# A change to a kernel

A Trainium2 kernel in raw Bass. Each change is traced through the code before it is run; then its result is given, and at the end why.

## The inputs

From the reference program:

~~~python
D_MODEL = 1024
BATCH = 1
SEQ = 256
DEPTH = 2
N_A_LAYERS = DEPTH // 2
N_B_LAYERS = DEPTH - N_A_LAYERS
EPS = 1e-6
PLE_DIM = 256
D_FF = ((8 * D_MODEL // 3 + 255) // 256) * 256
A_KEY_DIM = 128
A_HEADS = D_MODEL // A_KEY_DIM
A_VAL_DIM = D_MODEL // A_HEADS
A_WIDTH = A_HEADS * A_KEY_DIM
A_CHUNK = 64
B_HEADS = 16
B_NOPE = 128
B_ROPE = 64
B_VDIM = 128
B_Q_LORA = 512
B_KV_LORA = 256
Q_BLOCK = 128
ROPE_THETA = 10000.0
HEAD_DIM = 64
SB_HEADS = 8
MOBA_HEADS = 8
SB_WIDTH = SB_HEADS * HEAD_DIM
MOBA_WIDTH = MOBA_HEADS * HEAD_DIM
SB_Q_BLOCK = 128
MOBA_BLOCK = 256
MOBA_TOPK = 3
MOBA_Q_CHUNK = 128
ROPE_THETA_2 = 500000.0
ROPE_DIM = HEAD_DIM // 4
D_FF_2 = -(-8 * D_MODEL // (3 * 256)) * 256
DEEPNORM_ALPHA = (2 * DEPTH) ** 0.25
DEEPNORM_BETA = (8 * DEPTH) ** -0.25
LN_EPS = 1e-5
IN_COLS = 3 * SB_WIDTH + 3 * MOBA_WIDTH + 2 * D_MODEL
_drawn_inputs = setup_inputs
def setup_inputs(seed=0):
    out = dict(first_inputs(seed))
    for name, value in second_inputs(seed + 1).items():
        if name != "x":
            out[name + "_2"] = value
    return out
def setup_inputs(seed=0):
    import zlib
    import numpy as np
    out = dict(_drawn_inputs(seed))
    spreads = {}
    factors = {'a_out_gain': 5.269,
     'kv_norm_in': 8.0,
     'kv_latent_norm': 8.0,
     'b_q_norm': 8.0,
     'final_norm': 2.798}
    for name, (base, spread) in spreads.items():
        noise = np.random.default_rng([zlib.crc32(name.encode()), seed]).standard_normal(out[name].shape)
        drawn = base * np.exp(spread * noise) if base else spread * noise
        out[name] = __import__('jax').numpy.asarray(drawn.astype(out[name].dtype))
    for name, factor in factors.items():
        out[name] = (out[name] * factor).astype(out[name].dtype)
    return out
~~~

## The kernel

This version passes the check below. Parts that the changes do not touch are left out, as marked.

~~~python
from contextlib import ExitStack, contextmanager
import numpy as np
import concourse.bass as bass
from concourse import mybir
F32 = mybir.dt.float32
F32R = mybir.dt.float32r
I32 = mybir.dt.int32
U32 = mybir.dt.uint32
ALU = mybir.AluOpType
ACT = mybir.ActivationFunctionType
AX = mybir.AxisListType
P = 128
S = 256
TB = S // P
D = 1024
KD = D // P
DFF = 2816
FC = 256
NFF = DFF // FC
PLE = 256
SLOT = 2048
RING = 3
A_HEADS, A_DIM = 8, 128
# ... lines 24 to 26 left out
C_HEADS, C_DIM = 8, 64
# ... lines 28 to 30 left out
SEG = P + S
TWO_PI = 2 * np.pi
PI_HI = 6.28125
PI_MID = float(np.float32(int((TWO_PI - PI_HI) * 2 ** 21) / 2 ** 21))
# ... lines 35 to 47 left out
for _name, _w in [("identity", P), ("rotate_mla", P), ("rotate_moba", P), ("causal", SEG), ("strict", SEG),
                  ("later", P), ("ones", S), ("levels", LEVELS * P), ("restart", S), ("moba_cos", S),
# ... lines 50 to 53 left out
def constants():
    c = np.zeros((P, N_CONST), np.float32)
    def put(name, a):
        at, w = CONST_AT[name]
        c[:, at:at + w] = a
    i = np.arange(P)
    put("identity", np.eye(P))
    def rotation(group, half):
        r = np.zeros((P, P))
        for g in range(0, P, group):
            for j in range(half):
                r[g + half + j, g + j] = -1.0
                r[g + j, g + half + j] = 1.0
        return r
    put("rotate_mla", rotation(B_ROPE, B_ROPE // 2))
# ... lines 69 to 76 stand in the diff
    for level in range(LEVELS - 1):
        m = 1 << level
        same = (i[:, None] // (2 * m)) == (i[None, :] // (2 * m))
        levels.append(same & (i[:, None] % (2 * m) < m) & (i[None, :] % (2 * m) >= m))
    put("levels", np.concatenate(levels, 1))
    put("restart", (np.arange(S) % 64 != 0).astype(np.float32)[None])
    pos = np.arange(S, dtype=np.float32)
    rope = C_DIM // 4
    freq = (np.float32(500000.0) ** (-np.arange(0, rope, 2, dtype=np.float32) / np.float32(rope))).astype(np.float32)
    ang = pos[None, :] * freq[:, None]
    cos, sin = np.ones((C_DIM, S), np.float32), np.zeros((C_DIM, S), np.float32)
    for h in (0, rope // 2):
        cos[h:h + rope // 2], sin[h:h + rope // 2] = np.cos(ang), np.sin(ang)
    put("moba_cos", np.tile(cos, (2, 1)))
    put("moba_sin", np.tile(sin, (2, 1)))
    e = np.arange(0, B_ROPE, 2, dtype=np.float32) / np.float32(B_ROPE)
    inv = (np.float32(1.0) / np.float32(10000.0) ** e).astype(np.float32)
    put("inv_freq", np.tile(inv, P // len(inv))[:, None])
# ... lines 95 to 105 left out
def unit_sizes():
    ffn = [SLOT] * (3 * NFF)
    for layer in range(2):
# ... lines 109 to 116 left out
        if layer == 0:
            yield from (SLOT, KD * P)
# ... lines 119 to 123 left out
UNITS = list(unit_sizes())
def stream(w):
# ... lines 126 to 137 left out
    def close(a, blocks):
        for k in range(0, blocks, 2):
            yield cut(a, k, 2, (0, D))
# ... lines 141 to 180 left out
        self.sems, self.n, self.rate, self.i = sems, {k: -v for k, v in behind.items()}, None, None
# ... lines 182 to 188 left out
        before, unit, units = dict(self.n), self.n.get("unit", 0), rate.get("unit", 0)
# ... lines 190 to 197 left out
    def repeat(self, engine, body, start, end, peel_last=False):
        before = dict(self.n)
# ... lines 200 to 208 left out
        before = dict(self.n)
# ... lines 210 to 214 left out
        for h in range(n - 2, n):
            body(h)
SIGNALS = """
landed0 landed1 landed2 hi_ready lo_ready unit_done
# ... lines 219 to 231 stand in the diff
          final_norm, ln_mix_g_2, ln_mix_b_2, ln_ffn_g_2, ln_ffn_b_2, weights, const, out, stop_after=None):
    ctx = ExitStack()
    with ctx:
        def sb(name, shape, dt=F32):
            return ctx.enter_context(nc.sbuf_tensor(name, shape, dt))
        raw = sb("raw", [P, RING, SLOT])
        w_hi = sb("w_hi", [P, RING, SLOT], F32R)
        w_lo = sb("w_lo", [P, RING, SLOT], F32R)
        res = sb("res", [P, TB, D])
        tok = sb("tok", [P, TB, D])
        fT_hi = sb("fT_hi", [P, KD, S], F32R)
# ... lines 243 to 248 stand in the diff
        silu = sb("silu", [P, TB, FC])
        hid = sb("hid", [P, TB, FC])
        p_sb = sb("p_sb", [P, 2, TB, PLE])
        kc = sb("kc", [P, N_CONST])
# ... lines 253 to 257 left out
        stat = sb("stat", [P, 16])
        eps_sb = sb("eps_sb", [P, 8])
# ... lines 260 to 273 left out
        soft, keep = [flat[:, i * 2 * SEG:(i + 1) * 2 * SEG].rearrange("p (h n) -> p h n", h=2) for i in range(2)]
# ... lines 275 to 277 left out
        sc, prob, probT = sb("sc", [P, 2, SEG]), sb("prob", [P, 2, SEG]), sb("probT", [P, 2, SEG])
        acc = ctx.enter_context(nc.psum_tensor("acc", [P, 4, 512], F32))
        wk = ctx.enter_context(nc.psum_tensor("wk", [P, 4, 512], F32))
        sems = {name: ctx.enter_context(nc.semaphore(name)) for name in SIGNALS}
        def kcol(name):
            at, w = CONST_AT[name]
            return kc[:, at:at + w]
        ident = kcol("identity")
# ... lines 286 to 289 left out
        def tile2(a):
            return a.unsqueeze(1).to_broadcast([P, 2, a.shape[-1]])
        def network(e):
            e.setup()
            for layer in range(2):
                e.norm("rms", True)
                e.ffn(0, first=layer == 0)
# ... lines 297 to 318 left out
            for layer in range(2):
# ... lines 320 to 322 left out
                    return
                e.branch("moba", layer)
                e.merge(layer)
                e.norm("layer", True)
# ... lines 327 to 333 stand in the diff
        block = ctx.enter_context(nc.Block())
        @block.sync
        def _(sp):
            at = Follow(sems, lo_ready=RING)
            def unit():
                u = at.n.get("unit", 0)
                at.n["unit"] = u + 1
                slot, n = u % RING, UNITS[u]
# ... lines 342 to 345 left out
                sp.dma_start(raw[:, slot, 0:n], weights[bass.ds(start, P * n)].rearrange("(p n) -> p n", p=P))\
                    .then_inc(sems[f"landed{slot}"], 16)
# ... lines 348 to 350 left out
            def mixer(heads):
                units(2)
                at.pipeline(sp, lambda h: units(2 * (not is_at(h, heads - 1)) + (not is_at(h, 0))), heads)
                unit()
            def rows(n):
# ... lines 356 to 366 left out
                for dst, src in pairs:
                    sp.dma_start(dst[:, n % 2, :], src.rearrange("(o d) -> o d", o=1).to_broadcast([P, D]))\
# ... lines 369 to 423 left out
        def _(pe):
            at = Follow(sems)
            def next_unit():
                slot = at.n.get("unit", 0) % RING
                at.n["unit"] = at.n.get("unit", 0) + 1
                pe.wait_ge(*at("hi_ready"))
                pe.wait_ge(*at("lo_ready"))
                return slot
            def product(o, lhs, rhs, start, stop):
                nc.tensor.matmul(o, lhs[0], rhs[0], start=start, stop=False, skip_group_check=True)
                nc.tensor.matmul(o, lhs[0], rhs[1], start=False, stop=False, skip_group_check=True)
                return nc.tensor.matmul(o, lhs[1], rhs[0], start=False, stop=stop, skip_group_check=True)
            def whole(o, lhs, rhs, start, stop):
                return nc.tensor.matmul(o, lhs, rhs, start=start, stop=stop, skip_group_check=True)
            def wt(slot, shape):
                k, n = shape
                return [t[:, slot, 0:k * n].rearrange("p (k n) -> p k n", k=k) for t in (w_hi, w_lo)]
            def done(ins):
                ins.then_inc(sems["unit_done"], 1)
            def late_setup():
                pe.wait_ge(*at("const_landed", 16))
                pe.wait_ge(*at("gains_landed", 16 * len(GAIN_ROWS)))
                nc.tensor.transpose(wk[:, 3, 0:N_GAINS], gain_rows[:, :], ident[0:N_GAINS, 0:N_GAINS])\
                    .then_inc(sems["gains_turned"], 1)
            def turn(src, nf, banks, n_ready=2):
                pe.wait_ge(*at("tokens_ready", n_ready))
                for b in range(nf // 2):
                    for f in range(2):
                        for tb in range(TB):
                            c = (2 * b + f) * P
                            last = nc.tensor.transpose(wk[:, banks[b], f * S + tb * P:f * S + (tb + 1) * P],
                                                       src[:, tb, c:c + P], ident)
                    last.then_inc(sems["turned"], 1)
                pe.wait_ge(*at("features_hi", nf // 2))
                pe.wait_ge(*at("features_lo", nf // 2))
            def turn_block(tb):
                pe.wait_ge(*at("tokens_ready"))
# ... lines 461 to 467 stand in the diff
                pe.wait_ge(*at("features_hi", 2))
                pe.wait_ge(*at("features_lo", 2))
            normed = [tok]
            def norm(kind, before_ffn=False):
# ... lines 472 to 476 left out
                normed[0] = tok if kind == "rms" else res
                turn_block(0)
                turned_out()
# ... lines 480 to 493 stand in the diff
                                       start=first and k == 0, stop=True)
                    if final and (k, tb) == (nk - 1, 0):
                        last.then_inc(sems["sums_ready"], 1)
                done(last)
            def whole_width(dst, lhs, k0, first, last_unit):
                w = wt(next_unit(), (2, D))
                order = [(k, tb) for tb in range(TB) for k in range(2)] if last_unit else \
                    [(k, tb) for k in range(2) for tb in range(TB)]
                for k, tb in order:
                    for half in range(2):
                        last = product(dst(tb, half), [t[:, k0 + k, tb * P:(tb + 1) * P] for t in lhs],
                                       [t[:, k, half * 512:(half + 1) * 512] for t in w],
                                       start=first and k == 0, stop=last_unit and k == 1)
                    if last_unit and (k, tb) == (1, 0):
# ... lines 508 to 557 stand in the diff
                        last = product(wk[:, 0, c * S:(c + 1) * S], [t[:, k, c * P:(c + 1) * P] for t in head_w[0]],
                                       [t[:, k, :] for t in (fT_hi, fT_lo)], start=k == 0, stop=k == KD - 1)
                    return last
                def token_major():
                    w = wt(next_unit(), (KD, 2 * P))
                    for tb in range(TB):
                        for k in range(KD):
                            last = product(wk[:, 1, tb * S:(tb + 1) * S],
                                           [t[:, k, tb * P:(tb + 1) * P] for t in (fT_hi, fT_lo)],
                                           [t[:, k, :] for t in w], start=k == 0, stop=k == KD - 1)
                    done(last)
                def level_scores(r):
                    for i in range(2):
                        n = 2 * r + i
                        for tb in range(TB):
                            c = slice(tb * P, (tb + 1) * P)
# ... lines 574 to 578 left out
                def body(h):
                    more = not is_at(h, A_HEADS - 1)
                    if not is_at(h, 0):
                        closing = next_unit()
                    if more:
                        head_w[0] = wt(next_unit(), (KD, 2 * P))
# ... lines 585 to 588 left out
                    if not is_at(h, 0):
                        pe.wait_ge(*at("hidden_hi"))
                        pe.wait_ge(*at("hidden_lo"))
# ... lines 592 to 615 left out
                    last.then_inc(sems["hidden_turned"], 1)
# ... lines 617 to 622 left out
                pe.wait_ge(*at("hidden_hi"))
                pe.wait_ge(*at("hidden_lo"))
# ... lines 625 to 638 left out
            def latent():
# ... lines 640 to 652 left out
                whole(wk[:, 1, S:2 * S], kcol("rotate_mla"), kr_raw[:, :], True, True).then_inc(sems["kr_rotated"], 1)
# ... lines 654 to 664 left out
            def mla():
# ... lines 666 to 701 left out
                def body(j):
                    more = not is_at(j, B_HEADS // 2 - 1)
                    pe.wait_ge(*at("kn_ready"))
                    if not is_at(j, 0):
                        pe.wait_ge(*at("hidden_hi"))
                        pe.wait_ge(*at("hidden_lo"))
                    for h in range(2):
                        for tb in range(TB):
                            nk = (tb + 1) * P
# ... lines 711 to 735 left out
                pe.wait_ge(*at("hidden_hi"))
                pe.wait_ge(*at("hidden_lo"))
                close(2, False, final=True)
            def branch(kind, layer):
# ... lines 740 to 759 left out
                def close_before(j):
                    pe.wait_ge(*at("hidden_hi"))
                    pe.wait_ge(*at("hidden_lo"))
# ... lines 763 to 765 left out
                def body_sb(j):
                    more = not is_at(j, C_HEADS // 2 - 1)
                    pe.wait_ge(*at("qk_ready", 3))
# ... lines 769 to 771 left out
                    last.then_inc(sems["z_done"], 1)
# ... lines 773 to 776 left out
                    pe.wait_ge(*at("keep_ready"))
# ... lines 778 to 781 left out
                    last.then_inc(sems["suffix_done"], 1)
# ... lines 783 to 785 left out
                    pe.wait_ge(*at("weight_ready"))
# ... lines 787 to 791 left out
                def body_moba(j):
                    more = not is_at(j, C_HEADS // 2 - 1)
                    pe.wait_ge(*at("qk_roped", 3))
                    for h in range(2):
                        for tb in range(TB):
                            nk = (tb + 1) * P
# ... lines 798 to 838 left out
        def _(act):
            at = Follow(sems)
            total = n_units[0]
            def seq(ins):
                ins.then_inc(sems["act_step"], 1)
                act.wait_ge(*at("act_step"))
            def split():
                n = at.n.get("unit", 0)
                if n >= total:
                    return
                at.n["unit"] = n + 1
                slot, size = n % RING, UNITS[n]
                act.wait_ge(*at(f"landed{slot}", 16))
                act.copy(w_hi[:, slot, 0:size], raw[:, slot, 0:size]).then_inc(sems["hi_ready"], 1)
            def unit_done():
                act.wait_ge(*at("unit_done"))
# ... lines 855 to 861 left out
            def late_setup():
                act.wait_ge(*at("gains_turned"))
                act.copy(gains[:, :], wk[:, 3, 0:N_GAINS]).then_inc(sems["gains_ready"], 1)
                act.wait_ge(*at("bounds_in_ready"))
                act.activation(lower[:, 0:2, :], lower[:, 0:2, :], ACT.Exp).then_inc(sems["bounds_exp"], 1)
# ... lines 867 to 869 left out
            def deviation(n, eps):
                act.wait_ge(*at("square_ready"))
                act.activation(stat[:, 2:2 + n], stat[:, 0:n], ACT.Sqrt, bias=eps_sb[:, eps:eps + 1])\
                    .then_inc(sems["deviation_ready"], 1)
            def turn(nf, banks, hi, name=None, c0=0):
                for b in range(nf // 2):
                    act.wait_ge(*at("turned"))
                    if name is None:
                        act.copy(hi[:, 2 * b:2 * b + 2, :], wk[:, banks[b], :].rearrange("p (f n) -> p f n", f=2))\
                            .then_inc(sems["features_hi"], 1)
                        continue
                    for f in range(2):
                        last = upper(hi[:, 2 * b + f, :], wk[:, banks[b], f * S:(f + 1) * S],
# ... lines 883 to 885 left out
            def norm(kind, before_ffn=False):
# ... lines 887 to 889 left out
                seq(act.activation(stat[:, 15:16], eps_sb[:, 2:3], ACT.Sqrt))
                for tb in range(TB):
                    act.wait_ge(*at("res_ready"))
                    if kind.startswith("rms"):
                        seq(act.activation(gate_sb[:, tb, :], res[:, tb, :], ACT.Square, scale=D ** -0.5,
                                           accum_out=stat[:, tb:tb + 1]))
                        act.activation(stat[:, 2 + tb:3 + tb], stat[:, tb:tb + 1], ACT.Sqrt, bias=eps_sb[:, 0:1])\
                            .then_inc(sems["root_ready"], 1)
                    else:
                        act.activation(stat[:, 2 + tb:3 + tb], mv[:, tb, 1:2], ACT.Sqrt, bias=eps_sb[:, 1:2])\
                            .then_inc(sems["root_ready"], 1)
                    if kind == "layer_last":
                        continue
# ... lines 903 to 909 stand in the diff
                if closed[0] or at.n["norm"] == 1:
                    split()
                closed[0] = False
            def hidden(src, nk=2, scale=None):
                upper(hT_hi[:, 0:nk, :], src.rearrange("p (f n) -> p f n", f=nk), scale)\
# ... lines 915 to 944 stand in the diff
                    act.wait_ge(*at("forget_done"))
                    act.activation(f_sb[:, 0, :], wk[:, 0, S:2 * S], ACT.Sigmoid).then_inc(sems["sigmoids_ready"], 1)
                    act.activation(f_sb[:, 1, :], wk[:, 0, S:2 * S], ACT.Sigmoid, scale=-1.0)\
                        .then_inc(sems["sigmoids_ready"], 1)
                def logarithms():
                    act.wait_ge(*at("forget_ready"))
                    act.activation(lg_sb[:, :], f_sb[:, 0, :], ACT.Ln).then_inc(sems["log_ready"], 1)
                def queries():
                    unit_done()
                    act.activation(q_sb[:, 0, :], wk[:, 0, 0:S], ACT.Copy, scale=A_DIM ** -0.5)\
                        .then_inc(sems["q_ready"], 1)
                    split()
                def decays():
                    for n in range(0, LEVELS, 4):
                        act.wait_ge(*at("decay_in_ready"))
                        act.activation(levels[:, n:n + 4, :], levels[:, n:n + 4, :], ACT.Exp)\
                            .then_inc(sems["decay_ready"], 1)
                def inputs():
                    unit_done()
                    act.copy(v_sb[:, :, 0:P], wk[:, 1, :].rearrange("p (t n) -> p t n", t=TB)[:, :, 0:P])\
# ... lines 965 to 969 left out
                def body(h):
                    more = not is_at(h, A_HEADS - 1)
# ... lines 972 to 974 left out
                    act.copy(cross[:, :], wk[:, 1, 0:P]).then_inc(sems["cross_ready"], 1)
                    if more:
                        logarithms()
                    if not is_at(h, 0):
# ... lines 979 to 983 left out
                    for tb in range(TB):
                        last = act.activation(rot1[:, tb, 0:P], wk[:, 2, tb * P:(tb + 1) * P], ACT.Square,
                                              scale=A_DIM ** -0.5, accum_out=stat[:, tb:tb + 1])
# ... lines 987 to 993 left out
                    act.wait_ge(*at("hidden_turned"))
# ... lines 995 to 1005 left out
            def ple(layer):
                act.wait_ge(*at("p_turned"))
                act.copy(pT_hi[:, :, :], wk[:, 2, :].rearrange("p (f n) -> p f n", f=2)).then_inc(sems["p_hi"], 1)
# ... lines 1009 to 1016 left out
            def latent():
# ... lines 1018 to 1020 left out
                act.copy(kr_raw[:, :], wk[:, 1, 0:S]).then_inc(sems["kr_raw_ready"], 1)
# ... lines 1022 to 1024 left out
            def softmax(scale):
                act.wait_ge(*at("max_ready"))
                for h in range(2):
                    for seg, (a, b) in enumerate(((0, P), (P, SEG))):
                        c = 2 * seg + h
                        last = act.activation(prob[:, h, a:b], sc[:, h, a:b], ACT.Exp, bias=stat[:, 4 + c:5 + c],
                                              scale=scale, accum_out=stat[:, 8 + c:9 + c])
                last.then_inc(sems["exp_ready"], 1)
            def first_probs():
                act.wait_ge(*at("probs_turned"))
                act.copy(probT[:, 0, :], wk[:, 2, 0:SEG]).then_inc(sems["probsT0_ready"], 1)
                at("probs_turned")
            def mla():
# ... lines 1038 to 1043 left out
                def queries():
                    unit_done()
                    act.copy(qr_sb[:, :], wk[:, 1, 0:S]).then_inc(sems["qr_raw_ready"], 1)
                    act.copy(q_sb[:, :, :], wk[:, 0, :].rearrange("p (h n) -> p h n", h=2))\
                        .then_inc(sems["qn_ready"], 1)
                def keys():
                    act.wait_ge(*at("kn_done"))
                    act.copy(k_sb[:, :, :], wk[:, 0, :].rearrange("p (h n) -> p h n", h=2))\
                        .then_inc(sems["kn_ready"], 1)
                def body(j):
                    more = not is_at(j, B_HEADS // 2 - 1)
                    softmax((B_NOPE + B_ROPE) ** -0.5)
                    if not is_at(j, 0):
# ... lines 1057 to 1065 left out
                    hidden(wk[:, 2, :])
# ... lines 1067 to 1076 left out
            def branch(kind, layer):
                scale = C_DIM ** -0.5
                def queries_keys():
                    unit_done()
                    if kind == "moba":
                        act.copy(rot1[:, :, :], wk[:, 0, :].rearrange("p (a n) -> p a n", a=2))\
                            .then_inc(sems["qr_raw_ready"], 1)
                        return
                    act.copy(q_sb[:, 0, :], wk[:, 0, 0:S]).then_inc(sems["qk_ready"], 1)
                    for h in range(2):
                        r = slice(h * C_DIM, (h + 1) * C_DIM)
# ... lines 1088 to 1098 stand in the diff
                    if more:
# ... lines 1100 to 1106 stand in the diff
                    act.wait_ge(*at("attn_done"))
                    hidden(wk[:, 1, S:2 * S], 1)
                def body_moba(j):
                    more = not is_at(j, C_HEADS // 2 - 1)
                    softmax(scale)
                    if not is_at(j, 0):
# ... lines 1113 to 1122 left out
                    hidden(wk[:, 1, S:2 * S], 1)
# ... lines 1124 to 1132 left out
                if kind == "sb":
                    for b in range(4):
                        act.copy(gate_sb[:, b // 2, (b % 2) * 512:(b % 2 + 1) * 512], acc[:, b, :])\
                            .then_inc(sems["branch_ready"], 1)
            def merge(layer):
# ... lines 1138 to 1148 left out
                turn(KD, (0, 1, 2, 3), fT_hi)
# ... lines 1150 to 1161 left out
        def _(dve):
            at = Follow(sems)
            total = n_units[0]
            def seq(ins):
                ins.then_inc(sems["dve_step"], 1)
                dve.wait_ge(*at("dve_step"))
            def split():
                n = at.n.get("unit", 0)
                if n >= total:
                    return
                at.n["unit"] = n + 1
                slot, size = n % RING, UNITS[n]
                dve.wait_ge(*at("hi_ready"))
                dve.tensor_tensor(w_lo[:, slot, 0:size], raw[:, slot, 0:size], w_hi[:, slot, 0:size].bitcast(F32),
                                  ALU.subtract)\
                    .then_inc(sems["lo_ready"], 1)
            def unit_done():
                dve.wait_ge(*at("unit_done"))
            def lower_part(lo, src, hi, scale=None):
                hi = hi.bitcast(F32)
                if scale is None:
                    return dve.tensor_tensor(lo, src, hi, ALU.subtract)
                return dve.scalar_tensor_tensor(lo, src, scale, hi, ALU.mult, ALU.subtract)
            def setup():
# ... lines 1186 to 1189 left out
                dve.memset(eps_sb[:, 7:8], 0.0).then_inc(sems["constants_ready"], 1)
# ... lines 1191 to 1226 left out
            def scaled(src, n, banks=False):
# ... lines 1228 to 1233 left out
                for tb in range(TB):
                    dve.tensor_scalar(tok[:, tb, 0:n], src(tb), stat[:, 4 + tb:5 + tb], None, ALU.mult)\
                        .then_inc(sems["tokens_ready"], 1)
            def turn(nf, banks, hi, lo, name=None, c0=0):
                for b in range(nf // 2):
                    dve.wait_ge(*at("features_hi"))
                    if name is None:
                        lower_part(lo[:, 2 * b:2 * b + 2, :], wk[:, banks[b], :].rearrange("p (f n) -> p f n", f=2),
                                   hi[:, 2 * b:2 * b + 2, :]).then_inc(sems["features_lo"], 1)
                        continue
                    for f in range(2):
                        last = lower_part(lo[:, 2 * b + f, :], wk[:, banks[b], f * S:(f + 1) * S],
                                          hi[:, 2 * b + f, :], gcol(name, c0 + 2 * b + f))
                    last.then_inc(sems["features_lo"], 1)
            def unchanged(tb):
                if at.n.get("norm", 0) == 1:
                    dve.wait_ge(*at(f"x{tb}_landed", 16))
                return dve.memset(eps_sb[:, 4 + tb:5 + tb], 0.0)
# ... lines 1252 to 1256 left out
            def adds(scale, alpha=1.0):
                def add(tb):
                    sums(tb)
                    r, a = res[:, tb, :], acc[:, 2 * tb:2 * tb + 2, :].rearrange("p b n -> p (b n)")
                    if alpha != 1.0:
                        return dve.scalar_tensor_tensor(r, r, alpha, a, ALU.mult, ALU.add)
                    return dve.scalar_tensor_tensor(r, a, scale, r, ALU.mult, ALU.add)
                pending[0] = add
            pending = [unchanged]
            def norm(kind, before_ffn=False):
# ... lines 1267 to 1269 left out
                dst = tok if kind == "rms" else res
                def lower_parts(tb):
                    if kind == "layer_last":
                        return
# ... lines 1274 to 1280 stand in the diff
                        dve.wait_ge(*at(f"norm_rows{n % 2}_landed", 16 if kind.startswith("rms") else 32))
                def settle(tb):
                    ins = pending[0](tb)
                    if kind.startswith("rms"):
                        ins.then_inc(sems["res_ready"], 1)
                    else:
                        seq(ins)
                def scale(tb):
                    r, root, inverse = res[:, tb, :], stat[:, 2 + tb:3 + tb], stat[:, 4 + tb:5 + tb]
                    if kind.startswith("rms"):
# ... lines 1291 to 1293 left out
                        dve.scalar_tensor_tensor(dst[:, tb, :], r, inverse, g, ALU.mult, ALU.mult)\
                            .then_inc(sems["tokens_ready"], 1)
                        return
                    for half in range(2):
                        last = dve.bn_stats(bn[:, tb, half, :], r[:, half * 512:(half + 1) * 512])
# ... lines 1299 to 1303 left out
                    seq(dve.scalar_tensor_tensor(r, r, mv[:, tb, 0:1], g, ALU.subtract, ALU.mult))
                    dve.scalar_tensor_tensor(r, r, inverse, b, ALU.mult, ALU.add)\
                        .then_inc(sems["tokens_ready" if kind == "layer" else "out_ready"], 1)
                settle(0)
                scale(0)
                settle(1)
                lower_parts(0)
                scale(1)
                if kind != "layer_last":
                    dve.memset(eps_sb[:, 6:7], 0.0).then_inc(sems["norm_rows_used"], 1)
                lower_parts(1)
                if pending[0] is not unchanged or n == 0:
                    split()
                pending[0] = unchanged
            def hidden(src, nk=2, scale=None):
# ... lines 1319 to 1349 stand in the diff
                    v = t.rearrange("p (n a m) -> p n a m", a=2, m=m)
                    return v[:, :, 0, :], v[:, :, 1, :]
                def forget(h):
                    dve.wait_ge(*at("sigmoids_ready", 2))
                    one_minus = lower[:, 3, bass.ds(h, 1)]
                    seq(dve.tensor_scalar(f_sb[:, 0, :], f_sb[:, 0, :], one_minus, lower[:, 2, bass.ds(h, 1)],
                                          ALU.mult, ALU.add))
                    dve.tensor_scalar(f_sb[:, 0, :], f_sb[:, 0, :], LN_FLOOR, None, ALU.max)\
                        .then_inc(sems["forget_ready"], 1)
                    dve.tensor_scalar(k_sb[:, 0, :], f_sb[:, 1, :], one_minus, None, ALU.mult)
# ... lines 1360 to 1362 left out
                def decays():
                    dve.wait_ge(*at("log_ready"))
                    dve.tensor_tensor_scan(b64[:, :], kcol("restart"), lg_sb[:, :], 0.0, ALU.mult, ALU.add)
                    seq(dve.tensor_tensor_scan(b256[:, :], kcol("ones"), lg_sb[:, :], 0.0, ALU.mult, ALU.add))
                    for n in range(LEVELS):
                        m = 1 << n
                        first, second = halves((b64 if m < 64 else b256)[:, :], m)
                        e_first, e_second = halves(levels[:, n, :], m)
                        ref = first[:, :, m - 1:m].to_broadcast([P, S // (2 * m), m])
                        dve.tensor_tensor(e_first, ref, first, ALU.subtract)
                        last = dve.tensor_tensor(e_second, second, ref, ALU.subtract)
                        if n % 4 == 3:
                            last.then_inc(sems["decay_in_ready"], 1)
                def decayed():
                    dve.wait_ge(*at("q_ready"))
                    for n in range(LEVELS):
# ... lines 1379 to 1382 left out
                        dve.tensor_tensor(e_first, e_first, halves(k_sb[:, 0, :], m)[0], ALU.mult)
                        last = dve.tensor_tensor(e_second, e_second, halves(q_sb[:, 0, :], m)[1], ALU.mult)
                    last.then_inc(sems["level_in_ready"], 1)
                def merge_scores(r):
                    dve.wait_ge(*at("level_done"))
                    for i in range(2):
                        n = 2 * r + i
                        mask = tile2(kcol("levels")[:, n * P:(n + 1) * P])
# ... lines 1391 to 1395 left out
                        ins = dve.copy_predicated(at_sb[:, :, :], mask.bitcast(U32), got)
                        if i == 0:
                            seq(ins)
                        else:
                            ins.then_inc(sems["level_merged"], 1)
# ... lines 1401 to 1435 left out
            def ple(layer):
# ... lines 1437 to 1442 left out
                def add(tb):
# ... lines 1444 to 1466 left out
            def softmax(scale):
# ... lines 1468 to 1471 left out
                dve.tensor_scalar(stat[:, 4:8], stat[:, 0:4], -scale, None, ALU.mult).then_inc(sems["max_ready"], 1)
# ... lines 1473 to 1479 left out
            def second_probs():
                dve.wait_ge(*at("probs_turned", 2))
                dve.tensor_copy(probT[:, 1, :], wk[:, 3, 0:SEG]).then_inc(sems["probsT1_ready"], 1)
            def mla():
# ... lines 1484 to 1488 left out
                turn(4, (2, 3), fT_hi, fT_lo, "b_q_norm")
                def rotate():
                    unit_done()
                    dve.wait_ge(*at("qr_raw_ready"))
                    dve.tensor_tensor(rot1[:, 0, :], qr_sb[:, :], mla_cos[:, :], ALU.mult)
                def rotated():
                    dve.wait_ge(*at("qr_rotated"))
                    seq(dve.tensor_tensor(rot1[:, 1, :], wk[:, 1, S:2 * S], mla_sin[:, :], ALU.mult))
                    dve.tensor_tensor(rot2[:, 0, :], rot1[:, 0, :], rot1[:, 1, :], ALU.add)\
# ... lines 1498 to 1504 left out
                def body(j):
                    more = not is_at(j, B_HEADS // 2 - 1)
                    softmax((B_NOPE + B_ROPE) ** -0.5)
                    if not is_at(j, 0):
# ... lines 1509 to 1515 left out
                    hidden(wk[:, 2, :])
# ... lines 1517 to 1523 left out
            def branch(kind, layer):
                scale = C_DIM ** -0.5
                def values():
                    src = wk[:, 1, 0:2 * P].rearrange("p (t n) -> p t n", t=TB)
                    for h in range(2):
                        c = slice(h * C_DIM, (h + 1) * C_DIM)
# ... lines 1530 to 1555 stand in the diff
                    if more:
                        values()
                        split()
                def rotate():
                    unit_done()
                    dve.wait_ge(*at("qr_raw_ready"))
                    dve.tensor_tensor(levels[:, 0:2, :], rot1[:, :, :], tile2(kcol("moba_cos")), ALU.mult)
                def rotated():
                    dve.wait_ge(*at("qr_rotated"))
                    seq(dve.tensor_tensor(rot2[:, :, :], wk[:, 0, :].rearrange("p (a n) -> p a n", a=2),
                                          tile2(kcol("moba_sin")), ALU.mult))
                    dve.tensor_tensor(q_sb[:, 0, :], levels[:, 0, :], rot2[:, 0, :], ALU.add)\
                        .then_inc(sems["qk_roped"], 1)
                    for h in range(2):
                        r = slice(h * C_DIM, (h + 1) * C_DIM)
                        dve.tensor_tensor(kz[r, h, :], levels[r, 1, :], rot2[r, 1, :], ALU.add)\
                            .then_inc(sems["qk_roped"], 1)
                    split()
                def body_moba(j):
                    more = not is_at(j, C_HEADS // 2 - 1)
                    softmax(scale)
                    if not is_at(j, 0):
# ... lines 1578 to 1585 left out
                    hidden(wk[:, 1, S:2 * S], 1)
# ... lines 1587 to 1601 left out
            def merge(layer):
                dve.wait_ge(*at("branch_ready", 4))
                for q in range(4):
                    which, half = q // 2, q % 2
# ... lines 1606 to 1656 left out
~~~

## The check

Each version is built for the chip and then run in the instruction-level simulator with its race detector on. The run must end, and the outputs must be finite and agree with the reference within bounds. A version can fail by a data race, a semaphore race, a deadlock, NaN or inf, wrong values, a read of memory that it has not written, or a refusal by the build. The simulator fills memory that was never written with NaN and refuses most reads of bytes that still belong to an earlier tile. The race detector takes semaphore waits and drains, with what follows from them, as order. Queue order serves between TensorE's matmuls and transposes, except in the row-tile case below; on another engine it does not order a compute instruction's write after an earlier compute instruction's read, whatever the distance. It also counts as data races, when nothing orders them, two engines on one PSUM bank and 32-partition quadrant, reads included; two matmuls from different row tiles of one tiling mode into one bank and quadrant; and two Pool instructions in which different Q7 cores both read or both write the same 16 partitions, the cores being counted from each operand's start partition. A wait on an engine's compute instruction covers its earlier compute instructions. Most reads of SBUF or PSUM bytes last written under another tensor's name are refused, padding included.

## Change 1, to the kernel above

~~~diff
--- before.py
+++ after.py
@@ -69,8 +69,8 @@
     put("rotate_moba", rotation(C_DIM, C_DIM // 8))
     tri = np.where(i[:, None] >= i[None, :], 0.0, -1e30)
     put("causal", np.concatenate([tri, np.zeros((P, P)), tri], 1))
-    past = (i[:, None] < i[None, :]).astype(np.float32)
-    put("strict", np.concatenate([past, np.ones((P, P)), past], 1))
+    past = np.where(i[:, None] < i[None, :], 0.0, -1e30)
+    put("strict", np.concatenate([past, np.zeros((P, P)), past], 1))
     put("later", (i[:, None] > i[None, :]))
     put("ones", 1.0)
     levels = [np.eye(P)]
@@ -219,13 +219,13 @@
 constants_ready ident_landed const_landed gains_landed x0_landed x1_landed p_landed pos_landed norm_rows0_landed norm_rows1_landed norm_rows_used
 out_ready out_landed gains_turned gains_ready bounds_in_ready bounds_exp angle_ready sin_ready zeros_ready
 sums_ready res_ready root_ready square_ready deviation_ready tokens_ready turned features_hi features_lo p_turned p_hi p_lo ple_gate_ready
-gate_up_done silu_ready hidden_ready hidden_turned hidden_hi hidden_lo
+silu_ready hidden_ready hidden_turned hidden_hi hidden_lo
 kr_raw_ready kr_rotated kr_ready
 sigmoids_ready q_ready forget_ready log_ready decay_in_ready decay_ready
 level_in_ready level_done level_merged cross_done cross_ready o_done o_dev_ready o_gated
 kn_ready v_ready qn_ready qr_raw_ready qr_rotated qr_ready scores_done max_ready exp_ready
 kn_done out_gate_ready forget_done probs_ready probs_turned probsT0_ready probsT1_ready attn_done
-qk_ready qk_roped z_done abs_ready softplus_ready keep_ready suffix_done weight_in_ready weight_exp weight_ready
+qk_ready qk_roped z_done scores_ready softplus_ready keep_ready suffix_done weight_in_ready weight_ready
 branch_ready gate_ready gate_used dve_step act_step
 """.split()
 def build(nc, x, p, positions, norm_gains, a_lb_logits, a_out_gain, kv_norm_in, kv_latent_norm, b_q_norm,
@@ -243,6 +243,8 @@
         fT_lo = sb("fT_lo", [P, KD, S], F32R)
         hT_hi = sb("hT_hi", [P, 2, S], F32R)
         hT_lo = sb("hT_lo", [P, 2, S], F32R)
+        hT2_hi = sb("hT2_hi", [P, 2, S], F32R)
+        hT2_lo = sb("hT2_lo", [P, 2, S], F32R)
         pT_hi, pT_lo = hT_hi, hT_lo
         cT_hi = sb("cT_hi", [P, 2, S], F32R)
         cT_lo = sb("cT_lo", [P, 2, S], F32R)
@@ -327,7 +329,7 @@
                 e.ffn(1, last=layer == 1)
                 e.norm("layer" if layer == 0 else "layer_last")
             e.finish()
-        NORM_BANKS = ((2, 3), (1, 2))
+        NORM_BANKS = (2, 3)
         n_units = [0]
         def is_at(h, k):
             return isinstance(h, int) and h == k
@@ -461,7 +463,7 @@
                 for b in range(2):
                     for i in range(4):
                         c = (4 * b + i) * P
-                        last = nc.tensor.transpose(wk[:, NORM_BANKS[tb][b], i * P:(i + 1) * P],
+                        last = nc.tensor.transpose(wk[:, NORM_BANKS[b], i * P:(i + 1) * P],
                                                    normed[0][:, tb, c:c + P], ident)
                     last.then_inc(sems["turned"], 1)
             def turned_out():
@@ -480,14 +482,14 @@
                 if not before_ffn:
                     turn_block(1)
                     turned_out()
-            def close(nk, first, slot=None, final=False):
+            def close(nk, first, slot=None, final=False, operand=(hT_hi, hT_lo)):
                 if slot is None:
                     slot = next_unit()
                 w = wt(slot, (nk, D))
                 order = [(k, tb) for tb in range(TB) for k in range(nk)] if final else \
                     [(k, tb) for k in range(nk) for tb in range(TB)]
                 for k, tb in order:
-                    lhs = [t[:, k, tb * P:(tb + 1) * P] for t in (hT_hi, hT_lo)]
+                    lhs = [t[:, k, tb * P:(tb + 1) * P] for t in operand]
                     for half in range(2):
                         last = product(acc[:, 2 * tb + half, :], lhs,
                                        [t[:, k, half * 512:(half + 1) * 512] for t in w],
@@ -508,50 +510,40 @@
                         last.then_inc(sems["sums_ready"], 1)
                 done(last)
             def ffn(second, last=False, first=False):
-                def part(slot, k0, tb):
+                def part(slot, k0, tokens, starts=True):
                     w = wt(slot, (4, 2 * FC))
-                    for k in range(4):
-                        ins = product(wk[:, tb, :], [t[:, k0 + k, tb * P:(tb + 1) * P] for t in (fT_hi, fT_lo)],
-                                      [t[:, k, :] for t in w], start=k0 + k == 0, stop=k0 + k == KD - 1)
+                    for f in range(4):
+                        o = wk[:, f // 2, :].rearrange("p (f n) -> p f n", f=2)[:, f % 2, tokens]
+                        for k in range(4):
+                            ins = product(o, [t[:, k, f * P:(f + 1) * P] for t in w],
+                                          [t[:, k0 + k, tokens] for t in (fT_hi, fT_lo)],
+                                          start=starts and k0 + k == 0 and f % 2 == 0, stop=k0 + k == KD - 1)
                     return ins
-                def half(k0):
-                    slot = next_unit()
-                    ins = part(slot, k0, 0)
-                    if k0:
-                        ins.then_inc(sems["gate_up_done"], 1)
-                    done(part(slot, k0, 1))
-                def turn_hidden():
-                    for f in range(2):
-                        for tb in range(TB):
-                            last = nc.tensor.transpose(wk[:, 2, f * S + tb * P:f * S + (tb + 1) * P],
-                                                       hid[:, tb, f * P:(f + 1) * P], ident)
-                    last.then_inc(sems["hidden_turned"], 1)
                 def body(j):
-                    pe.wait_ge(*at("hidden_ready", 2))
-                    half(0)
-                    turn_hidden()
-                    half(4)
+                    pe.wait_ge(*at("hidden_ready"))
+                    for k0 in (0, 4):
+                        done(part(next_unit(), k0, slice(0, S)))
                     pe.wait_ge(*at("hidden_hi"))
                     pe.wait_ge(*at("hidden_lo"))
                     close(2, is_at(j, 1))
+                blocks = [slice(tb * P, (tb + 1) * P) for tb in range(TB)]
                 slots = [next_unit()]
-                part(slots[0], 0, 0)
+                part(slots[0], 0, blocks[0])
                 turn_block(1)
                 slots.append(next_unit())
-                part(slots[1], 4, 0).then_inc(sems["gate_up_done"], 1)
+                part(slots[1], 4, blocks[0])
                 turned_out()
-                done(part(slots[0], 0, 1))
-                done(part(slots[1], 4, 1))
+                done(part(slots[0], 0, blocks[1], starts=False))
+                done(part(slots[1], 4, blocks[1]))
                 if first:
                     late_setup()
                 at.repeat(pe, body, 1, NFF)
-                pe.wait_ge(*at("hidden_ready", 2))
-                turn_hidden()
                 if first:
                     pe.wait_ge(*at("gains_ready"))
+                pe.wait_ge(*at("hidden_ready"))
                 pe.wait_ge(*at("hidden_hi"))
                 pe.wait_ge(*at("hidden_lo"))
-                close(2, False, final=True)
+                close(2, False, final=True, operand=(hT2_hi, hT2_lo))
             def hgrn():
                 def feature_major(c):
                     for k in range(KD):
@@ -903,7 +895,7 @@
                     for b in range(2):
                         act.wait_ge(*at("turned"))
                         act.copy(fT_hi[:, 4 * b:4 * b + 4, tb * P:(tb + 1) * P],
-                                 wk[:, NORM_BANKS[tb][b], :].rearrange("p (f n) -> p f n", f=4))\
+                                 wk[:, NORM_BANKS[b], :].rearrange("p (f n) -> p f n", f=4))\
                             .then_inc(sems["features_hi"], 1)
                 if closed[0]:
                     unit_done()
@@ -915,30 +907,31 @@
                     .then_inc(sems["hidden_hi"], 1)
             def ffn(second, last=False, first=False):
                 def gate():
-                    act.wait_ge(*at("gate_up_done"))
-                    act.activation(silu[:, 0, :], wk[:, 0, 0:FC], ACT.Silu).then_inc(sems["silu_ready"], 1)
-                    unit_done()
-                    act.activation(silu[:, 1, :], wk[:, 1, 0:FC], ACT.Silu).then_inc(sems["silu_ready"], 1)
-                    split()
+                    unit_done()
+                    act.activation(silu[:, :, :], wk[:, 0, :].rearrange("p (f n) -> p f n", f=2), ACT.Silu)\
+                        .then_inc(sems["silu_ready"], 1)
+                    split()
+                def hidden_upper(dst=hT_hi):
+                    act.wait_ge(*at("hidden_ready"))
+                    act.copy(dst[:, :, :], hid[:, :, :]).then_inc(sems["hidden_hi"], 1)
                 def body(j):
                     unit_done()
-                    act.wait_ge(*at("hidden_turned"))
-                    hidden(wk[:, 2, :])
                     split()
                     gate()
-                    if not is_at(j, NFF - 1):
-                        unit_done()
-                        split()
+                    if is_at(j, NFF - 1):
+                        hidden_upper(hT2_hi)
+                        unit_done()
+                    else:
+                        unit_done()
+                        hidden_upper()
+                    split()
                 unit_done()
                 split()
                 gate()
+                hidden_upper()
                 if first:
                     late_setup()
                 at.repeat(act, body, 1, NFF, peel_last=True)
-                act.wait_ge(*at("hidden_turned"))
-                hidden(wk[:, 2, :])
-                unit_done()
-                split()
                 closed[0] = True
             def hgrn():
                 def forget():
@@ -1088,11 +1081,11 @@
                         act.copy(kz[r, h, :], wk[r, 0, S:2 * S]).then_inc(sems["qk_ready"], 1)
                 def body_sb(j):
                     more = not is_at(j, C_HEADS // 2 - 1)
-                    act.wait_ge(*at("z_done"))
-                    act.activation(sc[:, :, :], wk[:, 2:4, 0:SEG], ACT.Abs).then_inc(sems["abs_ready"], 1)
-                    act.wait_ge(*at("abs_ready"))
-                    seq(act.activation(sc[:, :, :], sc[:, :, :], ACT.Exp, scale=-scale))
-                    act.activation(soft[:, :, :], sc[:, :, :], ACT.Ln, bias=1.0).then_inc(sems["softplus_ready"], 1)
+                    act.wait_ge(*at("scores_ready"))
+                    seq(act.activation(soft[:, :, :], sc[:, :, :], ACT.Abs))
+                    seq(act.activation(soft[:, :, :], soft[:, :, :], ACT.Exp, scale=-1.0))
+                    act.activation(soft[:, :, :], soft[:, :, :], ACT.Ln, bias=1.0).then_inc(sems["softplus_ready"], 1)
+                    seq(act.activation(stat[:, 15:16], eps_sb[:, 2:3], ACT.Exp))
                     if not is_at(j, 0):
                         unit_done()
                         split()
@@ -1100,7 +1093,7 @@
                         queries_keys()
                         split()
                     act.wait_ge(*at("weight_in_ready"))
-                    act.activation(soft[:, :, :], sc[:, :, :], ACT.Exp).then_inc(sems["weight_exp"], 1)
+                    act.activation(probT[:, :, :], sc[:, :, :], ACT.Exp).then_inc(sems["weight_ready"], 1)
                     if more:
                         unit_done()
                         split()
@@ -1274,7 +1267,7 @@
                     for b in range(2):
                         dve.wait_ge(*at("features_hi"))
                         lower_part(fT_lo[:, 4 * b:4 * b + 4, tb * P:(tb + 1) * P],
-                                   wk[:, NORM_BANKS[tb][b], :].rearrange("p (f n) -> p f n", f=4),
+                                   wk[:, NORM_BANKS[b], :].rearrange("p (f n) -> p f n", f=4),
                                    fT_hi[:, 4 * b:4 * b + 4, tb * P:(tb + 1) * P]).then_inc(sems["features_lo"], 1)
                 def rows_landed(tb):
                     if tb == 0:
@@ -1319,31 +1312,42 @@
                 dve.wait_ge(*at("hidden_hi"))
                 lower_part(hT_lo[:, 0:nk, :], src.rearrange("p (f n) -> p f n", f=nk), hT_hi[:, 0:nk, :], scale)\
                     .then_inc(sems["hidden_lo"], 1)
+                at("hidden_lo")
             def ffn(second, last=False, first=False):
                 def gate():
-                    for tb in range(TB):
-                        dve.wait_ge(*at("silu_ready"))
-                        dve.tensor_tensor(hid[:, tb, :], silu[:, tb, :], wk[:, tb, FC:2 * FC], ALU.mult)\
-                            .then_inc(sems["hidden_ready"], 1)
-                    unit_done()
-                    split()
+                    unit_done()
+                    if started[0]:
+                        dve.wait_ge(*at("hidden_lo"))
+                    started[0] = True
+                    dve.wait_ge(*at("silu_ready"))
+                    dve.tensor_tensor(hid[:, :, :], silu[:, :, :], wk[:, 1, :].rearrange("p (f n) -> p f n", f=2),
+                                      ALU.mult).then_inc(sems["hidden_ready"], 1)
+                def hidden_lower(dst=hT_lo, hi=hT_hi):
+                    dve.wait_ge(*at("hidden_hi"))
+                    lower_part(dst[:, :, :], hid[:, :, :], hi[:, :, :]).then_inc(sems["hidden_lo"], 1)
                 def body(j):
                     unit_done()
-                    hidden(wk[:, 2, :])
                     split()
                     gate()
-                    if not is_at(j, NFF - 1):
-                        unit_done()
-                        split()
+                    if is_at(j, NFF - 1):
+                        hidden_lower(hT2_lo, hT2_hi)
+                        split()
+                        unit_done()
+                    else:
+                        split()
+                        unit_done()
+                        hidden_lower()
+                    split()
+                started = [False]
                 unit_done()
                 split()
                 gate()
+                split()
+                hidden_lower()
                 if first:
                     late_setup()
                 at.repeat(dve, body, 1, NFF, peel_last=True)
-                hidden(wk[:, 2, :])
-                unit_done()
-                split()
+                at("hidden_lo")
                 adds(0.5, ALPHA if second else 1.0)
             def hgrn():
                 def halves(t, m):
@@ -1530,26 +1534,23 @@
                         dve.tensor_copy(vz[:, :, h, c], src[:, :, c]).then_inc(sems["v_ready"], 1)
                 def body_sb(j):
                     more = not is_at(j, C_HEADS // 2 - 1)
-                    z = wk[:, 2:4, 0:SEG]
-                    strict = tile2(kcol("strict"))
-                    dve.wait_ge(*at("abs_ready"))
-                    seq(dve.tensor_scalar(keep[:, :, :], z, scale, 0.0, ALU.mult, ALU.min))
+                    dve.wait_ge(*at("z_done"))
+                    dve.scalar_tensor_tensor(sc[:, :, :], wk[:, 2:4, 0:SEG], scale, tile2(kcol("strict")),
+                                             ALU.mult, ALU.add).then_inc(sems["scores_ready"], 1)
+                    if not is_at(j, 0):
+                        unit_done()
+                        split()
                     dve.wait_ge(*at("softplus_ready"))
-                    seq(dve.tensor_tensor(prob[:, :, :], keep[:, :, :], soft[:, :, :], ALU.subtract))
-                    seq(dve.scalar_tensor_tensor(keep[:, :, :], z, -scale, prob[:, :, :], ALU.mult, ALU.add))
-                    dve.tensor_tensor(keep[:, :, :], keep[:, :, :], strict, ALU.mult).then_inc(sems["keep_ready"], 1)
-                    if not is_at(j, 0):
+                    dve.scalar_tensor_tensor(keep[:, :, :], sc[:, :, :], 0.0, soft[:, :, :], ALU.max, ALU.add)\
+                        .then_inc(sems["keep_ready"], 1)
+                    seq(dve.scalar_tensor_tensor(prob[:, :, :], sc[:, :, :], 0.0, soft[:, :, :],
+                                                 ALU.min, ALU.subtract))
+                    if more:
                         unit_done()
                         split()
                     dve.wait_ge(*at("suffix_done"))
-                    dve.tensor_tensor(sc[:, :, :], prob[:, :, :], wk[:, 2:4, 0:SEG], ALU.add)\
+                    dve.tensor_tensor(sc[:, :, :], prob[:, :, :], wk[:, 2:4, 0:SEG], ALU.subtract)\
                         .then_inc(sems["weight_in_ready"], 1)
-                    if more:
-                        unit_done()
-                        split()
-                    dve.wait_ge(*at("weight_exp"))
-                    dve.tensor_tensor(probT[:, :, :], soft[:, :, :], strict, ALU.mult)\
-                        .then_inc(sems["weight_ready"], 1)
                     if more:
                         unit_done()
                     hidden(wk[:, 1, S:2 * S], 1)
~~~

### Trace

1. Hunks in order.
 - `strict` becomes additive, 0 or -1e30.
 - SIGNALS drops `gate_up_done` and `weight_exp`; `abs_ready` becomes `scores_ready`.
 - New `hT2_hi`/`hT2_lo`, [P,2,256] each.
 - `NORM_BANKS` becomes (2, 3) for both token blocks (PE, ACT, DVE).
 - `close` gains `operand`.
 - PE `ffn` is feature-major into wk banks 0 and 1, with no hidden transposes.
 - ACT `ffn`: one Silu over bank 0, `hidden_upper`, a rearranged tail.
 - ACT `body_sb`: Abs/Exp/Ln in place in `soft`, a dummy Exp into `stat[:, 15:16]`, final Exp into `probT`.
 - DVE `hidden` counts `hidden_lo`; DVE `ffn` and `body_sb` are rewritten.

2. NORM_BANKS. Does `turn_block(1)` overwrite banks 2 and 3 while block 0 is being evacuated? `turn_block(0)` is followed by `turned_out()`, which waits `features_hi` 2 and `features_lo` 2, so both ACT copies and both DVE subtractions are finished. ACT and DVE index the same banks. The gains transpose into bank 3 comes after block 1's `turned_out()`. Closed.

3. PSUM accumulation in `part`. Bank 0 holds f=0 in columns 0:256 and f=1 in 256:512; bank 1 holds f=2 and 3. `start=starts and k0 + k == 0 and f % 2 == 0`.
 - In `body`, f=0,k=0 clears bank 0 on all four quadrants. The Trainium skill's PSUM page says a matmul without the flag overwrites where the bit is clear, so f=1's first matmul overwrites and later ones add; f=2 does the same for bank 1.
 - In the prologue, the block 0 call clears both banks and sets bits only on columns 0:128 and 256:384. The `starts=False` call for block 1 finds columns 128:256 and 384:512 clear and overwrites. A start there would have erased block 0's bits, but none is given and block 0's sums are already complete.
 - Unit 4..7 has `k0 + k != 0`, so it adds. The weight columns f*128 are gate, gate, up, up, matching Silu on bank 0 and the multiply on bank 1.

4. Bank 1 is now written before `turn_block(1)`. Could an earlier phase still read it? The PE has just waited for ACT's and DVE's block 0 features, and a wait on an engine's compute instruction covers its earlier compute instructions. Closed.

5. FFN counts. DVE increments `hidden_ready` once per gate: 11 in all. PE waits once in each of bodies 1..10 and once after: 11. ACT waits once in the prologue and ten times in bodies. `silu_ready` is 11 against 11. `hidden_hi` and `hidden_lo` are 11 each, against PE's 10 plus 1.

6. Units. PE per body: two gate/up units, then the close of j-1. ACT per body: `unit_done`, split, `unit_done` in `gate`, split, `unit_done`, split. DVE likewise. In body 10 the close of 9 is awaited after `hidden_upper(hT2_hi)`. The old tail's `unit_done`/split has moved into that body, and `closed[0]` still takes the final close in `norm`. Totals agree, and each split follows one `unit_done`.

7. Operand reuse in body 5. ACT waits for the close of 4, then copies hid 5 into `hT_hi`. DVE's earlier read of `hT_hi` is covered because DVE waits `hidden_lo` before writing hid 5, and ACT waits that write's `hidden_ready`. In body 10 the close of 9 may still read hT, but the result goes into hT2, which among the closes only the final one reads. Reuse of hT2 in a later FFN follows the `unit_done` in `norm`.

8. `hid` overwritten: ACT's read is covered by the earlier `hidden_hi` wait in `hidden_lower`, DVE's own read by the `hidden_lo` wait. In an FFN's first gate `started[0]` is False, so is DVE's previous read open? The norm in between passes `seq` waits on later DVE instructions, which cover it. After the loop `at("hidden_lo")` brings the count to 11, and `hidden` adds one per increment elsewhere. The hgrn tail on DVE is left out, so its use of `hidden` cannot be read.

9. FFN deadlock. DVE's second split needs ACT's split, which follows Silu only. ACT's `hidden_upper` needs DVE's multiply, which needs Silu. PE's wait on `gains_ready` needs ACT's late setup, which follows the prologue's `hidden_upper`; DVE's `hidden_lower` needs nothing later from ACT. No cycle.

10. SB arithmetic. sc = z·scale + mask. soft = ln(1 + exp(-|sc|)): for a masked element Abs is 1e30, Exp gives 0 and Ln(1) gives 0. keep = max(sc,0) + soft is softplus, 0 where masked. Formerly keep was -softplus times the mask and the suffix was added; now the sign is flipped and the suffix is subtracted. prob = min(sc,0) - soft is log-sigmoid, or -1e30 where masked, so the final Exp gives 0. All values are finite, and the former multiplication by `strict` is not needed.

11. SB hazards. `sc` on a new trip: DVE waited `hidden_hi` of the previous trip, which follows ACT's Exp read. `soft` rewritten: `scores_ready` follows the `seq` covering DVE's reads. `keep` rewritten: the previous `suffix_done` covers PE's reads. Banks 2 and 3: ACT no longer reads them, and DVE's read of z precedes `keep_ready`. `sc` rewritten after the suffix: `softplus_ready` covers ACT's Abs. `probT`: ACT waited the previous `attn_done`. Each `wk` operand is the only PSUM input of its DVE instruction.

12. Earlier `unit_done` waits in DVE's `body_sb`. For j > 0 the close's wait now precedes `keep_ready`. Could PE close only after waiting `keep_ready`? The deciding PE lines between `z_done` and `keep_ready` are left out; `close_before` itself needs the previous trip's hidden and its weight unit. ACT's two matching waits sit before `weight_in_ready`, so both units precede PE's `weight_ready` wait. Nothing printed shows a cycle.

13. Dummy Exp: `eps_sb[:, 2:3]` is the column `norm` already feeds to Sqrt, and column 15 is the one that Sqrt already writes. `hT2` adds 4 KiB per partition; the total cannot be formed. ACT and DVE write it as F32R before the first matmul.

14. Forecast: no fault follows from the printed lines. The riskiest new access is `hid`/`hT` reuse in the FFN loop, closed by `dve.wait_ge(*at("hidden_lo"))` and the close's `unit_done`. The remaining doubt is the unprinted PE order in `body_sb` and the `hidden_lo` counts in hgrn. A pass is expected.

Verdict before the run: it passes the check (chance of passing: 82 in 100).

### Result

The version passed the check.

## Why change 1 passed

A near version failed with a data race:

~~~text
PsumBankConflict: PSUM bank conflict (core 0): Activation READ(wk) and the earlier PE WRITE(wk) both use PSUM bank 4, partitions 0-31, and nothing orders them: the earlier instruction is PE instruction #2716 and engine Activation is only synchronized with PE instructions through #2697.
Prior Instruction I-2226 :  PE Matmult out=[dt.float32@wk_set+256:[[2048, 128], [1, 256]]] in=[dt.float32r@fT_hi_set+512:[[2048, 128], [1, 256]], dt.float32r@w_hi_set+5248:[[6144, 128], [1, 128]]] start_tensor_calc=False stop_tensor_calc=False tile_size=(128, 128) tile_position=(0, 0) 
[cut]
~~~

From that version to this one:

~~~diff
--- before.py
+++ after.py
@@ -511,5 +511,5 @@
                 done(last)
             def ffn(second, last=False, first=False):
-                def part(slot, k0, tokens):
+                def part(slot, k0, tokens, starts=True):
                     w = wt(slot, (4, 2 * FC))
                     for f in range(4):
@@ -518,5 +518,5 @@
                             ins = product(o, [t[:, k, f * P:(f + 1) * P] for t in w],
                                           [t[:, k0 + k, tokens] for t in (fT_hi, fT_lo)],
-                                          start=k0 + k == 0, stop=k0 + k == KD - 1)
+                                          start=starts and k0 + k == 0 and f % 2 == 0, stop=k0 + k == KD - 1)
                     return ins
                 def body(j):
@@ -534,5 +534,5 @@
                 part(slots[1], 4, blocks[0])
                 turned_out()
-                done(part(slots[0], 0, blocks[1]))
+                done(part(slots[0], 0, blocks[1], starts=False))
                 done(part(slots[1], 4, blocks[1]))
                 if first:
@@ -541,4 +541,5 @@
                 if first:
                     pe.wait_ge(*at("gains_ready"))
+                pe.wait_ge(*at("hidden_ready"))
                 pe.wait_ge(*at("hidden_hi"))
                 pe.wait_ge(*at("hidden_lo"))
~~~

The likeliest place to break is reuse of `wk` bank 0 between an FFN's prologue and its first `body`. `body` writes banks 0 and 1 after `pe.wait_ge(*at("hidden_ready"))`; that wait is what shows ACT's Silu and DVE's multiply have read them. DVE raises `hidden_ready` 11 times per FFN. PE waits 10 times in `body` and once more after the loop, so its count stays level.

The near version lacks that last wait. PE then counts 10 per FFN, and in the second FFN the first `body` wait asks for 11, already met. PE overwrites bank 0 while ACT's prologue Silu may still read it.

The message fits. PSUM bank 4 is `wk` bank 0 (`acc` has four banks). The write is at +256 and 256 wide: f=1, k=2, in `body`. With 3 matmuls per product, 12 + 6 = 18 precede it, so 2716 − 18 = 2698, the instruction right after #2697. ACT's last ordered PE instruction is therefore likely the prologue's last matmul. The reader is likely Silu, and the FFN not the first, whose `late_setup` would add a transpose.

The near version's `start` on every f is a second hazard: by the PSUM page, f=1's start clears f=0's bits, so the k0=4 half would overwrite. Its effect on the values is not shown. The present `f % 2 == 0` condition prevents it.

On a chip. No chip run of this version is shown, and a pass in the simulator leaves that open.

The trace in hindsight. Step 5 decided it: it recounted `hidden_ready` as 11 raised, and on PE 10 in the bodies plus one after the loop. It did not say that this wait keeps bank 0 and 1 writes behind Silu and the multiply in the next FFN. Step 14 instead named `hid`/`hT` reuse as the riskiest access, closed by `hidden_lo`. Step 3 gave the true reason for the start flags. Step 12 rested on left-out PE lines, and step 8 left hgrn's use of `hidden` open; the pass settles both for the simulator. Step 8's `seq` cover is printed for the layer norm, while part of the rms path is left out.

To carry over. When a change replaces several semaphore waits by fewer across a repeated phase, count each engine's increments and waits per phase, the tail included: a count one short makes the next phase's first wait already met.
